# A change to a kernel

A Trainium2 kernel in raw Bass. Each change is traced through the code before it is run; then its result is given, and at the end why.

## The inputs

From the reference program:

~~~python
D_MODEL = 1024
BATCH = 1
SEQ = 1024
DEPTH = 1
DEC_BATCH = 8
DEC_SEQ = 1
PAST_LEN = 4096
PAGE_SIZE = 128
H_A = 4
DK_A = 32
DV_A = 2 * DK_A
W_A = H_A * DV_A
Q_BLOCK = 128
D_LRU = D_MODEL // 2
N_LRU_BLOCKS = 8
LRU_BLOCK = D_LRU // N_LRU_BLOCKS
CONV_W = 4
LRU_C = 8.0
H_C = 4
DH_C = 64
W_C = H_C * DH_C
DIL_PATTERNS = ((128, 1), (512, 4), (2048, 16))
MAX_WINDOW = 2048
D_MIX = W_A + D_LRU + W_C
SPLIT_SIZES = (W_A, W_A, W_A, W_A, D_LRU, D_LRU, W_C, W_C, W_C, W_C)
D_IN = sum(SPLIT_SIZES)
RMS_EPS = 1e-6
kernel_name = "hymba_diffattn_rglru_dilated_step"
_drawn_inputs = setup_inputs
def setup_inputs(seed: int = 0) -> dict:
    key = jax.random.key(seed)
    ks = jax.random.split(key, 26)
    n_pages = PAST_LEN // PAGE_SIZE
    n_used = DEC_BATCH * n_pages
    n_pool = n_used + max(1, n_used // 4)
    w_buf = min(MAX_WINDOW, PAST_LEN)
    page_table = jax.random.permutation(ks[0], n_pool)[:n_used].reshape(DEC_BATCH, n_pages).astype(jnp.int32)
    u = jax.random.uniform(ks[1], (DEPTH, D_LRU), jnp.float32, 0.9, 0.999)
    a0 = u ** (1.0 / LRU_C)
    lru_lambda = jnp.log(a0) - jnp.log1p(-a0)
    return {
        "x_prompt": _normal(ks[2], (BATCH, SEQ, D_MODEL)),
        "x_sample": _normal(ks[3], (DEC_BATCH, DEC_SEQ, D_MODEL)),
        "cache_a_k": _normal(ks[4], (DEPTH, n_pool, PAGE_SIZE, H_A, 2 * DK_A)),
        "cache_a_v": _normal(ks[5], (DEPTH, n_pool, PAGE_SIZE, H_A, DV_A)),
        "state_conv": _normal(ks[6], (DEPTH, DEC_BATCH, CONV_W - 1, D_LRU)),
        "state_lru": _normal(ks[7], (DEPTH, DEC_BATCH, D_LRU), 0.5),
        "cache_c_k": _normal(ks[8], (DEPTH, DEC_BATCH, w_buf, H_C, DH_C)),
        "cache_c_v": _normal(ks[9], (DEPTH, DEC_BATCH, w_buf, H_C, DH_C)),
        "page_table": page_table,
        "ln_pre": 1.0 + _normal(ks[10], (DEPTH, D_MODEL), 0.05),
        "ln_post": 1.0 + _normal(ks[11], (DEPTH, D_MODEL), 0.05),
        "w_in": _normal(ks[12], (DEPTH, D_MODEL, D_IN), D_MODEL ** -0.5),
        "w_out": _normal(ks[13], (DEPTH, D_MIX, D_MODEL), D_MIX ** -0.5),
        "lam_q1": _normal(ks[14], (DEPTH, DK_A), 0.1),
        "lam_k1": _normal(ks[15], (DEPTH, DK_A), 0.1),
        "lam_q2": _normal(ks[16], (DEPTH, DK_A), 0.1),
        "lam_k2": _normal(ks[17], (DEPTH, DK_A), 0.1),
        "subln_g": 1.0 + _normal(ks[18], (DEPTH, DV_A), 0.05),
        "conv_w": _normal(ks[19], (DEPTH, CONV_W, D_LRU), CONV_W ** -0.5),
        "conv_b": _normal(ks[20], (DEPTH, D_LRU), 0.01),
        "w_rgate": _normal(ks[21], (DEPTH, N_LRU_BLOCKS, LRU_BLOCK, LRU_BLOCK), LRU_BLOCK ** -0.5),
        "b_rgate": _normal(ks[22], (DEPTH, D_LRU), 0.01),
        "w_igate": _normal(ks[23], (DEPTH, N_LRU_BLOCKS, LRU_BLOCK, LRU_BLOCK), LRU_BLOCK ** -0.5),
        "b_igate": _normal(ks[24], (DEPTH, D_LRU), 0.01),
        "lru_lambda": lru_lambda,
    }
def setup_inputs(seed=0):
    import zlib
    import numpy as np
    out = dict(_drawn_inputs(seed))
    spreads = {}
    factors = {'lam_q1': 3.442,
     'lam_k1': 8.0,
     'lam_q2': 8.0,
     'lam_k2': 5.517,
     'b_rgate': 22.058,
     'b_igate': 8.0}
    for name, (base, spread) in spreads.items():
        noise = np.random.default_rng([zlib.crc32(name.encode()), seed]).standard_normal(out[name].shape)
        drawn = base * np.exp(spread * noise) if base else spread * noise
        out[name] = __import__('jax').numpy.asarray(drawn.astype(out[name].dtype))
    for name, factor in factors.items():
        out[name] = (out[name] * factor).astype(out[name].dtype)
    return out
~~~

## The kernel

This version passes the check below. Parts that the changes do not touch are left out, as marked.

~~~python
from contextlib import ExitStack
import concourse.bass as bass
from concourse import mybir
P = 128
S = 1024
NB = 8
SW = S + NB
D = 1024
KT = D // P
HA, DKA = 4, 32
HC, DHC = 4, 64
HCA = 2 * HA
W_BR = 256
DL = 512
PAGES, PAGE = 32, 128
QPP = P // PAGES
PPP = PAGE // QPP
CH = 4
NCH = PPP // CH
NK = NB * NCH
SCALE_A, SCALE_C = DKA ** -0.5, DHC ** -0.5
EPS = 1e-6
LAM_INIT = 0.2
NEG = -1.0e30
CW = SW // 3
F32, F32R = mybir.dt.float32, mybir.dt.float32r
I32, U32 = mybir.dt.int32, mybir.dt.uint32
ALU = mybir.AluOpType
ACT = mybir.ActivationFunctionType
AX = mybir.AxisListType.X
TILES = [("qa0", 0), ("qa1", 128), ("ka0", 256), ("ka1", 384), ("va0", 512), ("va1", 640),
# ... lines 32 to 35 left out
NAMES = [n for n, _ in TILES]
NT = len(TILES)
TI = {n: t for t, n in enumerate(NAMES)}
KEPT = ["qa0", "qa1", "qc0", "qc1", "ka0", "ka1", "kc0", "kc1", "xb0", "xb1", "xb2", "xb3"]
PASSING = [n for n in NAMES if n not in KEPT]
GATES = [n for n in NAMES if n[0] == "g"]
GATE_AT = {n: i for i, n in enumerate(GATES)}
MIX = ["qa0", "qa1", "xb0", "xb1", "xb2", "xb3", "qc0", "qc1"]
def mix_scale(n):
    return {"qa": 1.0, "qc": 0.5, "xb": 0.25}[n[:2]]
PSTEPS = NT * KT
K_FIRST, V_LAG = 1, 16
def k_step(n):
    return K_FIRST + 3 * n
def v_step(m):
    return k_step(m + V_LAG)
K_AT = {k_step(n): n for n in range(NK)}
V_AT = {v_step(m): m for m in range(NK)}
MAX_AT = {max(k_step(NCH * b + NCH - 1), 36 + b): b for b in range(NB)}
assert all(v_step(NCH * b) >= s + 11 for s, b in MAX_AT.items())
MAX_LAGS = {b: (1, 2, 3, 3, 4, 6) if b == NB - 1 else (4, 5, 8, 9, 12, 15) if b else (3, 4, 6, 7, 8, 10) for b in range(NB)}
TURN_AT, REDUCE_AT, SPREAD_AT, SUB_AT, EXP_AT, SUM_AT = ({s + MAX_LAGS[b][i]: b for s, b in MAX_AT.items()}
                                                        for i in range(6))
PICK_AT = {v_step(NCH * b + NCH - 1) + 4: b for b in range(NB)}
C_STEP = {(13 + b) * KT: b for b in range(NB)}
JOBS = [(8 * 1 + 2, "param", 0, 0), (8 * 1 + 5, "state", 0, 0),
        (8 * 4 + 1, "rows", 0, 0), (8 * 8 + 1, "rows", 1, 0), (8 * 12 + 1, "rows", 2, 0),
        (8 * 16 + 1, "rows", 3, 0), (8 * 16 + 3, "tail", 0, 0)]
for _n in ("ka0", "ka1", "va0", "va1", "vc0", "vc1", "kc0", "kc1"):
    for _h in range(2):
        JOBS.append((8 * (TI[_n] + 1) + 3 + 3 * _h, "turn", _n, _h))
for _s, _b in C_STEP.items():
    JOBS.append((_s + 13, "cpv", _b, 0))
JOBS.append((142, "sgate", 0, 0))
S_CONV, S_PRE, S_TANH, S_LOG, S_EXP, S_SQ, S_ROOT, S_H = (131, 133, 134, 137), 145, 148, 151, 154, 157, 161, (166, 168)
assert S_CONV[0] > KT * (TI["xb3"] + 1) and S_H[1] > KT * (TI["gb3"] + 1)
SPLIT_AT = [(NT - 7) * KT + 3, (NT - 6) * KT + 3, (NT - 3) * KT + 3, (NT - 3) * KT + 6]
JOBS.sort()
JOB_NO = {(k, a, h): i for i, (_, k, a, h) in enumerate(JOBS)}
JOB_AT = {s: i for i, (s, _, _, _) in enumerate(JOBS)}
TURNS = [j for j in JOBS if j[1] == "turn"]
assert len(JOB_AT) == len(JOBS)
NQ = S // P
UNITS = [(h, q) for h in range(HA + HC) for q in range(NQ)]
NU = len(UNITS)
LRU_AT = {1 + 11 * f: f for f in range(4)}
NORM_AT = {47: 0, 55: 1}
MIX_C_AT = 52
S_TAIL, S_NEW, S_A, S_MS, S_RMS, S_GA, S_C, S_MIXH, S_MIXL = 27, 28, range(30, 35), 35, 36, 37, range(38, 43), 43, 44
WO_AT = {41 + k: k for k in range(KT)}
YS_AT = {51 + i + i // 4: i for i in range(8)}
assert PSTEPS + 2 * S_TAIL > max(PICK_AT) and S_MIXL < min(YS_AT)
ITEMS = []
for _u in range(-1, NU):
    if _u + 1 < NU:
        ITEMS += [("s", _u + 1, c) for c in range(2 if UNITS[_u + 1][0] < HA else 1)]
    for _i in range(4):
        if _u - 2 - _i in LRU_AT:
            ITEMS += [("gate", LRU_AT[_u - 2 - _i], _i)]
    if _u - 2 in NORM_AT:
        ITEMS += [("norm", NORM_AT[_u - 2], 0)]
ITEM_NO = {it: i for i, it in enumerate(ITEMS)}
NS_BEFORE = [sum(x[0] == "s" for x in ITEMS[:i + 1]) for i in range(len(ITEMS))]
SCORE_NO = {it: NS_BEFORE[i] - 1 for it, i in ITEM_NO.items() if it[0] == "s"}
OTHER_NO = {it: i - NS_BEFORE[i] for it, i in ITEM_NO.items() if it[0] != "s"}
GROUPS = [(u, g) for u, (h, q) in enumerate(UNITS) for g in range(2 if q >= 4 else 1)]
GROUP_NO = {x: i for i, x in enumerate(GROUPS)}
def build(nc, a, o):
    with ExitStack() as ctx:
        def sem(name):
            return ctx.enter_context(nc.semaphore(name))
        top = [0]
        def at(name, shape, dt=F32):
            size = 4
            for n in shape[1:]:
                size *= n
            size = -(-size // 32) * 32
            t = nc.alloc_sbuf_tensor_at(name, shape, dt, offset=top[0])
            top[0] += size
            return t
        def dram(name, shape):
            return nc.dram_tensor(name, shape, F32, kind="Internal").ap()
# ... lines 118 to 122 left out
        QH, QL = [None, at("QH1", [P, S], F32R)], [None, at("QL1", [P, S], F32R)]
        KH, KL = [None, at("KH1", [P, S], F32R)], [None, at("KL1", [P, S], F32R)]
        v_a = at("v_a", [P, NQ, W_BR])
        E = [at(f"E{i}", [P, S]) for i in range(4)]
        T = [at(f"T{i}", [P, S]) for i in range(2)]
        PT = [at(f"PT{i}", [P, NQ, P]) for i in range(2)]
# ... lines 129 to 141 left out
        TMP = [at(f"TMP{i}", [P, SW]) for i in range(4)]
# ... lines 143 to 178 left out
        tile_of = {n: at(n, [P, SW]) for n in KEPT}
# ... lines 180 to 216 left out
        snat = at("snat", [NB, 16])
        ident = at("ident", [P, P])
        ones = at("ones", [P, P])
        bones = at("bones", [P, P])
        sel = at("sel", [P, 16])
        pageT = at("pageT", [P, NB], I32)
        quarter = at("quarter", [P, 1])
        index = at("index", [P, NB], U32)
        pT = at("pT", [P, 4, 8])
        sT = at("sT", [P, 4, 4 * NB])
        tail = rows[0][0:3, :]
        lam2 = at("lam2", [P, 2])
        neglam = at("neglam", [P, 1])
        eps = at("eps", [P, 1])
        ss = at("ss", [P, 16])
        rstd = at("rstd", [P, 16])
        yss = at("yss", [P, 16])
        yrs = at("yrs", [P, 16])
        gsub = at("gsub", [P, 1])
        c4 = at("c4", [P, 4])
        nc4 = at("nc4", [P, 4])
        sp = at("sp", [P, 6, 4])
        hb = at("hb", [P, 4, 2])
# ... lines 240 to 246 left out
        ps = ctx.enter_context(nc.psum_tensor("ps", [P, 8, 512], F32))
        flat = ps[:].rearrange("p b n -> p (b n)")
        MB, JB, RB, VB = 4, 5, 6, 7
# ... lines 250 to 311 left out
        picked, res_done = sem("picked"), sem("res_done")
        kc_used, mxc_done, mc_done = sem("kc_used"), sem("mxc_done"), sem("mc_done")
        mtc_done, mrc_done, mbc_done = sem("mtc_done"), sem("mrc_done"), sem("mbc_done")
        subc_done, exc_done, dsc_done = sem("subc_done"), sem("exc_done"), sem("dsc_done")
        picked_c, res_c_done = sem("picked_c"), sem("res_c_done")
        acc_zero = sem("acc_zero")
        split_done = sem("split_done")
        scored = sem("scored")
        score_read = sem("score_read")
        item_read = sem("item_read")
        exped = sem("exped")
        pd_done = sem("pd_done")
        turned = sem("turned")
        pt_out = sem("pt_out")
        attended, core_out = sem("attended"), sem("core_out")
        conv_done, lru_a, lru_om, lru_rt = sem("conv_done"), sem("lru_a"), sem("lru_om"), sem("lru_rt")
        lru_h, lru_mix = sem("lru_h"), sem("lru_mix")
        lru_sq = sem("lru_sq")
        lru_xi, lru_in, lru_last = sem("lru_xi"), sem("lru_in"), sem("lru_last")
# ... lines 331 to 343 left out
        NCONST = 19
        X_ORDER = Y_ORDER = [NQ] + list(range(NQ))
        PAST = cck.shape[1]
        C_ROWS = [slice(PAST - 128, PAST), slice(PAST - 512, PAST, 4), slice(0, PAST, 16)]
        def bank_of(t, c):
            return (3 * t + c) % 4
        def kind(t):
            n = NAMES[t]
            return "gate" if n[0] == "g" else ("v" if n[0] == "v" else "kept")
        def gate_no(t, c):
            return 3 * sum(kind(i) == "gate" for i in range(t)) + c + 1
        def slot_of(name):
            return PASSING.index(name) % 3
        def passing_free(eng, name):
            i = PASSING.index(name)
            if i >= 3:
                before = PASSING[i - 3]
                if before[0] == "v":
                    eng.wait_ge(job, JOB_NO["turn", before, 1] + 1)
                else:
                    n = sum(slot_of(g) == slot_of(before) for g in GATES[:GATE_AT[before] + 1])
                    eng.wait_ge(gate_out[slot_of(before)], 16 * n)
        def dest(t):
            n = NAMES[t]
            return tile_of[n] if n in tile_of else passing[slot_of(n)]
        EARLY_MIX = 2
        def pair_scored(p):
            u = UNITS.index((2 * p + 1, NQ - 1))
            return ITEM_NO["s", u, 1 if p < 2 else 0] + 1
        def keep_free(eng, it):
            i = ITEM_NO[it]
            if i >= 2:
                b = ITEMS[i - 2]
                if b[0] == "s":
                    eng.wait_ge(score_read, SCORE_NO[b] + 1)
                else:
                    eng.wait_ge(item_read, OTHER_NO[b] + 1)
        def score_bank(it):
            return flat[:, (ITEM_NO[it] % 2) * S:(ITEM_NO[it] % 2 + 1) * S]
        ALL_CHUNKS = 3 * NT
        NGATE = 3 * len(GATES)
        def stage1_over(eng):
            eng.wait_ge(proj, ALL_CHUNKS)
            eng.wait_ge(evac, ALL_CHUNKS)
            eng.wait_ge(gated, NGATE)
            eng.wait_ge(job_out, len(JOBS))
        def gates_stored(eng):
            for i in range(3):
                eng.wait_ge(gate_out[i], 16 * sum(slot_of(g) == i for g in GATES))
        def a_tail(eng):
            eng.wait_ge(res_done, NB)
            eng.wait_ge(res_c_done, NB)
        def y_before(i):
            return ys_raw[:] if i == 0 else flat[:, ((i - 1) % 3) * D:((i - 1) % 3 + 1) * D]
        block = ctx.enter_context(nc.Block())
        @block.sync
        def _(sp):
            n_const = [0]
            def load(dst, src, slow=False):
                sp.dma_start(dst, src, allow_slow_non_contiguous=slow).then_inc(consts_in, 16)
                n_const[0] += 1
            def load_x(i):
                if i >= 3:
                    sp.wait_ge(xn_done, i - 2)
                s = X_ORDER[i]
                src = x_d[s * P:(s + 1) * P, :] if s < NQ else xs_d
                n = P if s < NQ else NB
                sp.dma_start(xraw[i % 3][0:n, :], src).then_inc(x_in[i % 3], 16)
            def load_w(t):
                if t >= 2:
                    sp.wait_ge(wl_done, t - 1)
                c = TILES[t][1]
                sp.dma_start(wraw[t % 2][:], w_in[:, :, c:c + P]).then_inc(w_landed[t % 2], 16)
            pt = a["page_table"].rearrange("b j -> j b")
            load_x(0)
            sp.dma_start(ident[:], a["c_ident"]).then_inc(first_in, 16)
            sp.dma_start(g_pre[:], a["ln_pre"][0].partition_broadcast(P)).then_inc(first_in, 16)
            load_x(1)
# ... lines 422 to 457 left out
            def load_kc(b):
                for i, r in enumerate(C_ROWS):
                    sp.dma_start(kc[:, i, :], cck[b, r, :]).then_inc(kc_in, 16)
# ... lines 461 to 529 left out
            def load_wo(k):
                if k < 2:
                    sp.wait_ge(split_done, 16)
                else:
                    sp.wait_ge(wol_done, k - 1)
                sp.dma_start(wo_raw[k % 2], w_out[k]).then_inc(wo_in[k % 2], 16)
# ... lines 536 to 539 left out
            for u in range(NU + 1):
                h, q = UNITS[u] if u < NU else (8, 0)
                if u == UNITS.index((HA, 2)):
                    sp.wait_ge(scored, ITEM_NO["s", UNITS.index((HA, 1)), 0] + 1)
                    sp.wait_ge(split_done, 8)
                    sp.dma_start(v_c[:], nat_out["vc"]).then_inc(vc_nat_in, 16)
# ... lines 546 to 550 left out
                if u - 11 in LRU_AT:
                    f = LRU_AT[u - 11]
                    sp.wait_ge(lru_in, f + 1)
                    sp.dma_start(TMP[1][:], gate_d[GATE_AT[f"gb{f}"]]).then_inc(gate_in, 16)
                    sp.wait_ge(lru_last, f + 1)
                    sp.dma_start(lr_p[0, 0, f * P:(f + 1) * P].unsqueeze(1), w1[:, 10, f:f + 1],
                                 allow_slow_non_contiguous=True).then_inc(misc_out, 16)
                if u in NORM_AT:
                    p = NORM_AT[u]
                    if p == 0:
                        sp.wait_ge(lru_h, 4)
                    else:
                        sp.wait_ge(nrm_done, 1)
                    sp.dma_start(TMP[2][:], gate_d[GATE_AT[f"ga{p}"]]).then_inc(norm_gate_in, 16)
                if u == MIX_C_AT - 4:
                    sp.wait_ge(lru_h, 4)
                    sp.dma_start(TMP[3][:], gate_d[GATE_AT["gc0"]]).then_inc(c_gate_in[0], 16)
                if u - 4 in NORM_AT and NORM_AT[u - 4] == 1:
                    sp.wait_ge(scored, ITEM_NO["norm", 1, 0] + 1)
                    sp.dma_start(TMP[0][:], gate_d[GATE_AT["gc1"]]).then_inc(c_gate_in[1], 16)
            sp.wait_ge(mix_c, 1)
            sp.dma_start(g_post[:], a["ln_post"][0].partition_broadcast(P)).then_inc(gpost_in, 16)
            for f in range(4):
                sp.dma_start(lr_s[0].rearrange("b (f p) -> f p b", p=P)[f], w1[:, 11, NB * f:NB * (f + 1)],
                             allow_slow_non_contiguous=True).then_inc(misc_out, 16)
            sp.wait_ge(ml_done, 6)
            def load_res(i):
                if i >= 2:
                    sp.wait_ge(y_add, i - 1)
                s = Y_ORDER[i]
                src = x_d[s * P:(s + 1) * P, :] if s < NQ else xs_d
                sp.dma_start(x_res[i % 2][0:P if s < NQ else NB, :], src).then_inc(res_in[i % 2], 16)
            load_res(0)
            load_res(1)
            for i, s in enumerate(Y_ORDER):
                sp.wait_ge(y_add, i + 1)
                n = P if s < NQ else NB
# ... lines 588 to 598 left out
        def _(pool):
            n_link = [0]
            def link(ins):
                n_link[0] += 1
                ins.then_inc(pool_link, 1)
                pool.wait_ge(pool_link, n_link[0])
            def split_w(t):
                pool.wait_ge(wh_done, t + 1)
                if t >= 2:
                    pool.wait_ge(proj, 3 * (t - 1))
                pool.tensor_tensor(wl[t % 2][:], wraw[t % 2][:], wh[t % 2][:].bitcast(F32), ALU.subtract)\
                    .then_inc(wl_done, 1)
            def load_k(n):
                if n >= 3:
                    pool.wait_ge(k_used, n - 2)
                b, c = divmod(n, NCH)
                pool.indirect_dma_start(kbuf[n % 3][:].rearrange("p s d -> p (s d)"), None, ck,
                                        bass.IndirectOffsetOnAxis(ap=index[:, b:b + 1], axis=0),
                                        element_offset=c * CH * W_BR).then_inc(k_in[n % 3], 16)
            def load_v(m):
                if m >= 3:
                    pool.wait_ge(v_used, m - 2)
                b, c = divmod(m, NCH)
                pool.indirect_dma_start(vbuf[m % 3][:].rearrange("p s d -> p (s d)"), None, cv,
                                        bass.IndirectOffsetOnAxis(ap=index[:, b:b + 1], axis=0),
                                        element_offset=c * CH * W_BR).then_inc(v_in[m % 3], 16)
            def sample_events(step):
                n = K_AT.get(step - 1)
                if n is not None:
                    if n + 3 < NK:
                        load_k(n + 3)
                m = V_AT.get(step - 1)
                if m is not None and m + 3 < NK:
                    load_v(m + 3)
# ... lines 633 to 640 left out
            def split_pair(p, i):
# ... lines 642 to 650 left out
                if p >= 2 and i == 0:
                    pool.wait_ge(scored, pair_scored(p - 2))
                src = tile_of[(("qa0", "qa1", "qc0", "qc1"), ("ka0", "ka1", "kc0", "kc1"))[i // 2][p]][:, 0:S]
                high, low = ((QH, QL), (KH, KL))[i // 2]
# ... lines 655 to 667 left out
            for u in range(NU):
# ... lines 669 to 678 left out
                if u - 9 in LRU_AT:
                    f = LRU_AT[u - 9]
                    pool.wait_ge(lru_rt, f + 1)
                    pool.wait_ge(lru_xi, f + 1)
                    pool.tensor_tensor(TMP[2][:, 0:S], TMP[2][:, 0:S], TMP[1][:, 0:S], ALU.mult).then_inc(lru_in, 1)
                if u - 12 in LRU_AT:
                    f = LRU_AT[u - 12]
                    h = tile_of[f"xb{f}"]
                    pool.wait_ge(lru_last, f + 1)
                    pool.wait_ge(gate_in, 16 * (f + 1))
                    pool.tensor_tensor(h[:, 0:S], h[:, 0:S], TMP[1][:, 0:S], ALU.mult).then_inc(lru_mix, 1)
                if u in NORM_AT:
                    p = NORM_AT[u]
# ... lines 692 to 694 left out
                    if p:
                        pool.wait_ge(nrm_done, 1)
                    pool.tensor_tensor(TMP[0][:, 0:S], t[:, 0:S], t[:, 0:S], ALU.mult).then_inc(sq_done, 1)
                if u in WO_AT:
                    k = WO_AT[u]
# ... lines 700 to 702 left out
                if u == MIX_C_AT:
                    t = tile_of["qc0"]
                    pool.wait_ge(core_out, 6 * NQ)
                    pool.wait_ge(c_gate_in[0], 16)
                    pool.tensor_tensor(t[:, 0:S], t[:, 0:S], TMP[3][:, 0:S], ALU.mult).then_inc(mix_c, 1)
        @block.scalar
        def _(act):
            n_link = [0]
            def link(ins):
                n_link[0] += 1
                ins.then_inc(act_link, 1)
                act.wait_ge(act_link, n_link[0])
            def split_w(t):
                act.wait_ge(w_landed[t % 2], 16 * (t // 2 + 1))
                if t >= 2:
                    act.wait_ge(proj, 3 * (t - 1))
                act.activation(wh[t % 2][:], wraw[t % 2][:], ACT.Copy).then_inc(wh_done, 1)
            def x_high(i):
                s = X_ORDER[i]
                w = P if s < NQ else NB
                for h in range(2):
                    u = 2 * i + h
                    act.wait_ge(x_turned, u + 1)
                    src = ps[:, u % 5, 0:4 * w].rearrange("p (k n) -> p k n", n=w)
                    act.activation(xh[:, 4 * h:4 * h + 4, s * P:s * P + w], src, ACT.Copy).then_inc(xh_done, 1)
# ... lines 728 to 825 left out
            def exp_a(b):
                act.wait_ge(sub_done, b + 1)
                if b >= 2:
                    act.wait_ge(v_used, NCH * (b - 1))
                    act.wait_ge(ds_done, b - 1)
                act.activation(ex[b % 2][:], sc[b % 2][:], ACT.Exp, scale=SCALE_A).then_inc(ex_done, 1)
            for step in range(PSTEPS + 8):
# ... lines 833 to 859 left out
                if step == S_ROOT:
                    act.wait_ge(s_lru, 3)
                    act.activation(w1[:, 5, :], w1[:, 5, :], ACT.Sqrt).then_inc(s_lru_act, 1)
            def exps(u):
                h, q = UNITS[u]
                w = (q + 1) * P
                for c in range(2 if h < HA else 1):
                    k = SCORE_NO["s", u, c]
                    e = (2 * u + c) % 4
                    act.wait_ge(score_read, k + 1)
                    if u >= 2:
                        act.wait_ge(pd_done, u - 1)
                        act.wait_ge(turned, GROUP_NO[u - 2, 1 if UNITS[u - 2][1] >= 4 else 0] + 1)
                    act.activation(E[e][:, 0:w], T[k % 2][:, 0:w], ACT.Exp, bias=negmax[:, k % 4:k % 4 + 1], scale=-1.0,
                                   accum_out=den[:, u % 4, c:c + 1]).then_inc(exped, 1)
            def pt_evac(u):
                h, q = UNITS[u]
                for g in range(2 if q >= 4 else 1):
                    nb = min(4, q + 1 - 4 * g)
                    i = GROUP_NO[u, g]
                    act.wait_ge(turned, i + 1)
                    if u >= 2:
                        act.wait_ge(attended, u - 1)
                    act.activation(PT[u % 2][:, 4 * g:4 * g + nb, :],
                                   ps[:, 4 + i % 2, 0:nb * P].rearrange("p (k n) -> p k n", n=P), ACT.Copy)\
                       .then_inc(pt_out, 1)
            def core_evac(u):
                h, q = UNITS[u]
                r = 64 * (h % 2)
                act.wait_ge(attended, u + 1)
                d = tile_of[("qa0", "qa1", "qc0", "qc1")[h // 2]]
                act.wait_ge(split_done, 4 * (h // 2 + 1))
                act.activation(d[r:r + 64, q * P:(q + 1) * P], ps[r:r + 64, RB, 128:256],
                               ACT.Copy).then_inc(core_out, 1)
            def other_items(u):
                for i in range(4):
                    if u - 2 - i in LRU_AT:
                        f, w, k0 = LRU_AT[u - 2 - i], i // 2, (i % 2) * 512
                        it = ("gate", f, i)
                        act.wait_ge(scored, ITEM_NO[it] + 1)
                        if i == 0 and f >= 1:
                            act.wait_ge(lru_mix, f)
                        act.activation(TMP[1 + w][:, k0:k0 + 512], score_bank(it)[:, 0:512], ACT.Tanh,
                                       bias=hb[:, f, w:w + 1], scale=0.5).then_inc(item_read, 1)
                if u - 4 in LRU_AT:
                    f = LRU_AT[u - 4]
                    act.wait_ge(item_read, OTHER_NO["gate", f, 1] + 1)
                    act.activation(TMP[3][:, 0:S], TMP[1][:, 0:S], ACT.Exp, bias=c4[:, f:f + 1], scale=c4[:, f:f + 1])\
                       .then_inc(lru_a, 1)
                if u - 6 in LRU_AT:
                    f = LRU_AT[u - 6]
                    act.wait_ge(lru_a, 2 * f + 1)
                    act.activation(TMP[1][:, 0:S], TMP[1][:, 0:S], ACT.Tanh, bias=nc4[:, f:f + 1], scale=nc4[:, f:f + 1])\
                       .then_inc(lru_a, 1)
            def root_steps(u):
                if u - 8 in LRU_AT:
                    act.wait_ge(lru_om, LRU_AT[u - 8] + 1)
                    act.activation(TMP[1][:, 0:S], TMP[1][:, 0:S], ACT.Sqrt).then_inc(lru_rt, 1)
                if u - 3 in NORM_AT:
                    p = NORM_AT[u - 3]
                    act.wait_ge(scored, ITEM_NO["norm", p, 0] + 1)
                    act.activation(TMP[1][:, 0:S], score_bank(("norm", p, 0)), ACT.Sqrt, bias=eps[:, 0:1])\
                       .then_inc(item_read, 1)
            def sample_last(u):
                if u == S_NEW:
                    act.wait_ge(s_dve, 5)
                    act.activation(w1[:, 0, :].rearrange("p (b h) -> p b h", h=HC), m_c[:], ACT.Exp, scale=SCALE_C)
                    act.activation(ds_a[:], m_a[:], ACT.Exp, scale=SCALE_A).then_inc(s_act, 1)
                if u == S_RMS:
                    act.wait_ge(s_pe, 1)
                    act.activation(w1[:, 9, 0:16], ps[:, VB, 64:80], ACT.Sqrt, bias=eps[:, 0:1]).then_inc(s_act, 1)
                if u == S_MIXH:
                    act.wait_ge(smix, 1)
                    act.activation(sxh[:], w1[:, 6:8, :].rearrange("p a (k b) -> p (a k) b", b=NB), ACT.Copy)\
                       .then_inc(sxh_done, 1)
            def mix_high(k):
                n = MIX[k]
                if n[0] == "x":
                    act.wait_ge(lru_mix, k - 1)
                elif n[1] == "a":
                    act.wait_ge(nrm_done, k + 1)
                else:
                    act.wait_ge(mix_c, k - 5)
                act.activation(mh[:, k, NB:SW], tile_of[n][:, 0:S], ACT.Copy, scale=mix_scale(n)).then_inc(mh_done, 1)
            def split_wo(k):
                if k == 0:
# ... lines 946 to 953 left out
                if k >= 6:
                    act.wait_ge(scored, pair_scored(2))
                act.wait_ge(wo_in[k % 2], 16 * (k // 2 + 1))
                act.activation(wo[k][:, 0, :], wo_raw[k % 2], ACT.Copy).then_inc(woh_done, 1)
            stage1_over(act)
            for u in range(NU + 2):
# ... lines 960 to 967 left out
                if u == NU:
                    act.wait_ge(scored, len(ITEMS))
                    for k in range(EARLY_MIX):
                        mix_high(k)
# ... lines 972 to 1004 left out
        def _(dve):
            n_link = [0]
            def link(ins):
                n_link[0] += 1
                ins.then_inc(dve_link, 1)
                dve.wait_ge(dve_link, n_link[0])
# ... lines 1011 to 1015 left out
            def x_low(i):
                s = X_ORDER[i]
                w = P if s < NQ else NB
                for h in range(2):
                    u = 2 * i + h
                    dve.wait_ge(xh_done, u + 1)
                    src = ps[:, u % 5, 0:4 * w].rearrange("p (k n) -> p k n", n=w)
                    dve.tensor_tensor(xl[:, 4 * h:4 * h + 4, s * P:s * P + w], src,
                                      xh[:, 4 * h:4 * h + 4, s * P:s * P + w].bitcast(F32), ALU.subtract)\
                       .then_inc(xl_done, 1)
# ... lines 1026 to 1039 left out
            def gate_chunks(t):
                d = passing[slot_of(NAMES[t])]
                for c in range(3):
                    dve.wait_ge(evac, 3 * t + c + 1)
                    src = ps[:, bank_of(t, c), 0:CW]
                    part = d[:, c * CW:(c + 1) * CW]
                    if c == 2:
                        link(dve.scalar_tensor_tensor(out=us[:, t, :], in0=part[:, CW - NB:CW], scalar=1.0,
                                                      in1=src[:, CW - NB:CW], op0=ALU.add, op1=ALU.mult))
                    dve.scalar_tensor_tensor(out=part, in0=part, scalar=1.0, in1=src, op0=ALU.add, op1=ALU.mult)\
                       .then_inc(gated, 1)
            def new_scores(e):
                w, d = ((HCA, DKA), (HC, DHC))[e]
                dve.wait_ge(job_out, JOB_NO["rows", 2 * e, 0] + 1)
                r = rows[0]
                tmp = prod[0:NB, 0, :]
                if k_done[0]:
                    dve.wait_ge(k_used, k_done[0])
                link(dve.tensor_tensor(tmp, r[:, 0:W_BR], r[:, W_BR:2 * W_BR], ALU.mult))
                dve.tensor_reduce(snat[:, 8 * e:8 * e + w], tmp.rearrange("p (h d) -> p h d", d=d), AX, ALU.add)\
                   .then_inc(snat_done, 1)
                dve.wait_ge(snat_done, e + 1)
# ... lines 1062 to 1076 left out
            def row_max(b):
                dve.wait_ge(sn_in[0], 16)
                dve.wait_ge(k_used, NCH * (b + 1))
                link(dve.tensor_reduce(mx_a[:, b, :], sc[b % 2][:].rearrange("p s h -> p h s"), AX, ALU.max))
                dve.tensor_tensor(mx_a[:, b, :], mx_a[:, b, :], sn_a[:, b, :], ALU.max).then_inc(mx_done, 1)
            def reduce_max(b):
                dve.wait_ge(mt_done, b + 1)
                if b >= 1:
                    dve.wait_ge(mb_done, b)
                link(dve.tensor_reduce(rm_a[:], ps[0:HCA, MB, 256:256 + P], AX, ALU.max))
                dve.tensor_scalar(dg_a[:], ident[0:HCA, 0:HCA], rm_a[:, 0:1], None, ALU.mult).then_inc(mr_done, 1)
            def reduce_max_c(b):
                dve.wait_ge(mtc_done, b + 1)
                if b >= 1:
                    dve.wait_ge(mbc_done, b)
                link(dve.tensor_reduce(rm_c[:], ps[0:HC, MB, 384:384 + P], AX, ALU.max))
                dve.tensor_scalar(dg_c[:], ident[0:HC, 0:HC], rm_c[:, 0:1], None, ALU.mult).then_inc(mrc_done, 1)
            def subtract_max(b):
                dve.wait_ge(mb_done, b + 1)
                dve.tensor_copy(m_a[:, b, :], ps[:, MB, 48:48 + HCA]).then_inc(m_done, 1)
                dve.wait_ge(m_done, b + 1)
                dve.tensor_tensor(sc[b % 2][:], sc[b % 2][:], m_a[:, b, :].unsqueeze(1).to_broadcast([P, PPP, HCA]),
                                  ALU.subtract).then_inc(sub_done, 1)
            def sum_exps(b):
                dve.wait_ge(ex_done, b + 1)
                dve.tensor_reduce(ds_a[:, b, :], ex[b % 2][:].rearrange("p s h -> p h s"), AX, ALU.add)\
                   .then_inc(ds_done, 1)
# ... lines 1104 to 1154 left out
            def par(i):
                return pT[:, :, i:i + 1].to_broadcast([P, 4, NB])
# ... lines 1157 to 1232 left out
            def mask_scores(u):
# ... lines 1234 to 1238 left out
                for c in range(2 if h < HA else 1):
                    it = ("s", u, c)
                    k = SCORE_NO[it]
                    dve.wait_ge(scored, ITEM_NO[it] + 1)
                    if k >= 2:
                        dve.wait_ge(exped, k - 1)
                    dve.tensor_tensor_reduce(T[k % 2][:, 0:w], score_bank(it)[:, 0:w], mask[:, S - w:S], -scale, 3.0e38,
                                             ALU.add, ALU.min, negmax[:, k % 4:k % 4 + 1]).then_inc(score_read, 1)
            def probs(u):
# ... lines 1248 to 1258 left out
                else:
                    dve.tensor_scalar(e0[:, 0:w], e0[:, 0:w], rden[:, u % 4, 0:1], None, ALU.mult).then_inc(pd_done, 1)
            def conv(f, part):
                x, y = tile_of[f"xb{f}"], TMP[0]
                if f == 0 and part == 0:
                    gates_stored(dve)
                if f >= 1 and part == 0:
                    dve.wait_ge(lru_xi, f)
                    dve.wait_ge(scored, ITEM_NO["gate", f - 1, 3] + 1)
                if part == 0:
                    link(dve.tensor_scalar(y[:, 0:S], x[:, 0:S], pT[:, f, 3:4], pT[:, f, 4:5], ALU.mult, ALU.add))
# ... lines 1270 to 1337 left out
            for u in range(NU + 1):
# ... lines 1339 to 1345 left out
                sample_last(u)
                for part in range(2):
                    if u - part in LRU_AT:
                        conv(LRU_AT[u - part], part)
                if u - 6 in LRU_AT:
                    f = LRU_AT[u - 6]
                    dve.wait_ge(item_read, OTHER_NO["gate", f, 3] + 1)
                    dve.scalar_tensor_tensor(out=TMP[2][:, 0:S], in0=TMP[2][:, 0:S], scalar=1.0, in1=TMP[0][:, 0:S],
                                             op0=ALU.add, op1=ALU.mult).then_inc(lru_xi, 1)
                if u - 7 in LRU_AT:
                    f = LRU_AT[u - 7]
                    dve.wait_ge(lru_a, 2 * f + 2)
                    dve.wait_ge(lru_sq, f + 1)
                    dve.scalar_tensor_tensor(out=TMP[1][:, 0:S], in0=tile_of[f"xb{f}"][:, 0:S], scalar=1.0,
                                             in1=TMP[1][:, 0:S], op0=ALU.add, op1=ALU.mult).then_inc(lru_om, 1)
                if u - 10 in LRU_AT:
                    f = LRU_AT[u - 10]
                    h = tile_of[f"xb{f}"]
                    dve.wait_ge(lru_in, f + 1)
                    dve.tensor_tensor_scan(h[:, 0:S], TMP[3][:, 0:S], TMP[2][:, 0:S], 0.0, ALU.mult, ALU.add)\
                       .then_inc(lru_h, 1)
                    dve.wait_ge(lru_h, f + 1)
                    dve.tensor_scalar(w1[:, 10, f:f + 1], h[:, S - 1:S], 0.5, None, ALU.mult).then_inc(lru_last, 1)
                for i in range(4):
                    if u - 4 - i in NORM_AT:
                        p = NORM_AT[u - 4 - i]
                        part = TMP[1][:, i * 256:(i + 1) * 256]
                        dve.wait_ge(item_read, OTHER_NO["norm", p, 0] + 1)
                        link(dve.reciprocal(part, part))
                if u - 7 in NORM_AT:
                    p = NORM_AT[u - 7]
                    link(dve.scalar_tensor_tensor(out=TMP[1][:, 0:S], in0=TMP[1][:, 0:S], scalar=gsub[:, 0:1],
                                                  in1=tile_of[f"qa{p}"][:, 0:S], op0=ALU.mult, op1=ALU.mult))
                if u - 8 in NORM_AT:
                    p = NORM_AT[u - 8]
                    dve.wait_ge(norm_gate_in, 16 * (p + 1))
                    dve.scalar_tensor_tensor(out=tile_of[f"qa{p}"][:, 0:S], in0=TMP[1][:, 0:S],
                                             scalar=0.5 * (1.0 - LAM_INIT), in1=TMP[2][:, 0:S],
                                             op0=ALU.mult, op1=ALU.mult).then_inc(nrm_done, 1)
            for k, n in enumerate(MIX):
                if k == 0:
                    dve.wait_ge(attended, NU)
                if k == EARLY_MIX:
                    t = tile_of["qc1"]
                    dve.wait_ge(core_out, NU)
                    dve.wait_ge(c_gate_in[1], 16)
                    dve.tensor_tensor(t[:, 0:S], t[:, 0:S], TMP[0][:, 0:S], ALU.mult).then_inc(mix_c, 1)
                dve.wait_ge(mh_done, k + 1)
                if k == 6:
                    dve.wait_ge(mix_c, 2)
                dve.scalar_tensor_tensor(out=ml[:, k, NB:SW], in0=tile_of[n][:, 0:S], scalar=mix_scale(n),
                                         in1=mh[:, k, NB:SW].bitcast(F32), op0=ALU.mult, op1=ALU.subtract)\
                   .then_inc(ml_done, 1)
            dve.wait_ge(gpost_in, 16)
            for s in range(NQ + 1):
                n = P if s else NB
                y = y_sb[s % 2][0:n, :]
                dve.wait_ge(y_rt, s + 1)
                link(dve.reciprocal(yrs[0:n, s:s + 1], yrs[0:n, s:s + 1]))
                dve.scalar_tensor_tensor(out=y, in0=y_before(s), scalar=yrs[0:n, s:s + 1], in1=g_post[0:n, :],
                                         op0=ALU.mult, op1=ALU.mult).then_inc(y_nrm, 1)
# ... lines 1407 to 1410 left out
        def _(pe):
            pe.wait_ge(first_in, 32)
            def early_q():
                pe.wait_ge(wl_done, 2)
                pe.wait_ge(xl_done, 2)
                out = ps[0:NB, JB, 0:W_BR]
                for kt in range(KT):
                    pe.matmul(out, xh[:, kt, S:SW], wh_both[:, :, kt, :], start=(kt == 0), stop=False)
                    pe.matmul(out, xl[:, kt, S:SW], wh_both[:, :, kt, :], start=False, stop=False)
                    ins = pe.matmul(out, xh[:, kt, S:SW], wl_both[:, :, kt, :], start=False, stop=(kt == KT - 1))
                ins.then_inc(early, 1)
# ... lines 1422 to 1474 left out
            def results_free():
                for s_, n_ in zip((core_out, res_done, res_c_done), in_rb):
                    if n_:
                        pe.wait_ge(s_, n_)
            def maxima_free():
                for s_, n_ in zip((mr_done, m_done, mrc_done, mc_done), in_mb):
                    if n_:
                        pe.wait_ge(s_, n_)
            def pick_c(b):
                pe.wait_ge(job_out, JOB_NO["cpv", b, 0] + 1)
                results_free()
                in_rb[2] += 1
                pe.wait_ge(dsc_done, b + 1)
                for j in range(2):
                    pe.matmul(ps[:, RB, 32 + 4 * j:36 + 4 * j], acc_c[:, j * P:(j + 1) * P], sel[:, 8:12], start=True, stop=True)
                pe.matmul(ps[:, RB, 40:44], ones[:], ds_c[:, b, :], start=True, stop=True).then_inc(picked_c, 1)
            def pick(b):
                pe.wait_ge(acc_out, b + 1)
                results_free()
                in_rb[1] += 1
                pe.wait_ge(ds_done, b + 1)
                for j in range(2):
                    pe.matmul(ps[:, RB, 8 * j:8 * j + 8], acc[:, j * P:(j + 1) * P], sel[:, 0:8], start=True, stop=True)
                pe.matmul(ps[:, RB, 16:24], ones[:], ds_a[:, b, :], start=True, stop=True).then_inc(picked, 1)
            def turn_max(b):
                pe.wait_ge(mx_done, b + 1)
                maxima_free()
                in_mb[0] += 1
                pe.transpose(ps[0:HCA, MB, 256:256 + P], mx_a[:, b, :], ident[:]).then_inc(mt_done, 1)
            def spread_max(b):
                pe.wait_ge(mr_done, b + 1)
                maxima_free()
                in_mb[1] += 1
                pe.matmul(ps[:, MB, 48:48 + HCA], ones[0:HCA, :], dg_a[:], start=True, stop=True).then_inc(mb_done, 1)
            def turn_max_c(b):
                pe.wait_ge(mxc_done, b + 1)
                maxima_free()
                in_mb[2] += 1
                pe.transpose(ps[0:HC, MB, 384:384 + P], mx_c[:, b, :], ident[:]).then_inc(mtc_done, 1)
            def spread_max_c(b):
                pe.wait_ge(mrc_done, b + 1)
                maxima_free()
                in_mb[3] += 1
                pe.matmul(ps[:, MB, 56:56 + HC], ones[0:HC, :], dg_c[:], start=True, stop=True).then_inc(mbc_done, 1)
# ... lines 1519 to 1572 left out
            def scores(u):
# ... lines 1574 to 1579 left out
                for c in range(2 if h < HA else 1):
# ... lines 1581 to 1585 left out
                    for k0 in range(0, w, 512):
# ... lines 1587 to 1589 left out
                        ins = pe.matmul(out[:, ck_], ql[r, cq], kh[r, ck_], start=False, stop=True)
                    ins.then_inc(scored, 1)
            def turn(u):
                h, q = UNITS[u]
# ... lines 1594 to 1621 left out
            for u in range(-1, NU + 2):
# ... lines 1623 to 1628 left out
                for i in range(4):
                    if u - 2 - i in LRU_AT:
                        f, w, k0 = LRU_AT[u - 2 - i], i // 2, (i % 2) * 512
                        it = ("gate", f, i)
                        pe.wait_ge(conv_done, f + 1)
                        keep_free(pe, it)
                        pe.matmul(score_bank(it)[:, 0:512], bdiag[:, f, w, :], TMP[0][:, k0:k0 + 512],
                                  start=True, stop=True).then_inc(scored, 1)
                if u - 2 in NORM_AT:
                    it = ("norm", NORM_AT[u - 2], 0)
                    pe.wait_ge(sq_done, NORM_AT[u - 2] + 1)
                    keep_free(pe, it)
                    for k0 in (0, 512):
                        ins = pe.matmul(score_bank(it)[:, k0:k0 + 512], bones[:], TMP[0][:, k0:k0 + 512],
                                        start=True, stop=True)
                    ins.then_inc(scored, 1)
                if u == S_MS:
                    pe.wait_ge(acc_out, NB)
                    pe.wait_ge(s_dve, 6)
                    pe.matmul(ps[:, VB, 64:80], bones[:], w1[:, 8, 0:16], start=True, stop=True).then_inc(s_pe, 1)
                if u in YS_AT:
                    n, i = divmod(YS_AT[u], 4)
                    if n == 0 and i == 0:
                        pe.wait_ge(s_act, 5)
                        pe.wait_ge(sxl_done, 1)
# ... lines 1654 to 1682 left out
_INS = ["x_prompt", "x_sample", "cache_a_k", "cache_a_v", "state_conv", "state_lru", "cache_c_k", "cache_c_v",
        "page_table", "ln_pre", "ln_post", "w_in", "w_out", "lam_q1", "lam_k1", "lam_q2", "lam_k2", "subln_g",
        "conv_w", "conv_b", "w_rgate", "b_rgate", "w_igate", "b_igate", "lru_lambda"]
_OUTS = [(1, S, D), (NB, 1, D), (1, 1, S, HA, 64), (1, 1, S, HA, 64), (1, NB, 1, HA, 64), (1, NB, 1, HA, 64),
# ... lines 1687 to 1709 left out
def kernel(**inputs):
# ... lines 1711 to 1716 left out
    for name, arr in {**given, **_constants()}.items():
        arrays[f"in_{name}"] = arr
        aps[name] = nc.dram_tensor(f"in_{name}", arr.shape, mybir.dt.from_np(arr.dtype), kind="ExternalInput").ap()
    outs = [nc.dram_tensor(f"out_{i}", list(s), F32, kind="ExternalOutput").ap() for i, s in enumerate(_OUTS)]
# ... lines 1721 to 1724 left out
~~~

## The check

Each version is built for the chip and then run in the instruction-level simulator with its race detector on. The run must end, and the outputs must be finite and agree with the reference within bounds. A version can fail by a data race, a semaphore race, a deadlock, NaN or inf, wrong values, a read of memory that it has not written, or a refusal by the build. The simulator fills memory that was never written with NaN and refuses most reads of bytes that still belong to an earlier tile. The race detector takes semaphore waits and drains, with what follows from them, as order. Queue order serves between TensorE's matmuls and transposes, except in the row-tile case below; on another engine it does not order a compute instruction's write after an earlier compute instruction's read, whatever the distance. It also counts as data races, when nothing orders them, two engines on one PSUM bank and 32-partition quadrant, reads included; two matmuls from different row tiles of one tiling mode into one bank and quadrant; and two Pool instructions in which different Q7 cores both read or both write the same 16 partitions, the cores being counted from each operand's start partition. A wait on an engine's compute instruction covers its earlier compute instructions. Most reads of SBUF or PSUM bytes last written under another tensor's name are refused, padding included.

## Change 1, to the kernel above

~~~diff
--- before.py
+++ after.py
@@ -93,11 +93,14 @@
         if _u - 2 - _i in LRU_AT:
             ITEMS += [("gate", LRU_AT[_u - 2 - _i], _i)]
     if _u - 2 in NORM_AT:
-        ITEMS += [("norm", NORM_AT[_u - 2], 0)]
+        ITEMS += [("ms", NORM_AT[_u - 2], 0)]
+    if _u - 5 in NORM_AT:
+        ITEMS += [("norm", NORM_AT[_u - 5], 0)]
 ITEM_NO = {it: i for i, it in enumerate(ITEMS)}
 NS_BEFORE = [sum(x[0] == "s" for x in ITEMS[:i + 1]) for i in range(len(ITEMS))]
 SCORE_NO = {it: NS_BEFORE[i] - 1 for it, i in ITEM_NO.items() if it[0] == "s"}
-OTHER_NO = {it: i - NS_BEFORE[i] for it, i in ITEM_NO.items() if it[0] != "s"}
+OTHERS = [it for it in ITEMS if it[0] in ("gate", "ms")]
+OTHER_NO = {it: i for i, it in enumerate(OTHERS)}
 GROUPS = [(u, g) for u, (h, q) in enumerate(UNITS) for g in range(2 if q >= 4 else 1)]
 GROUP_NO = {x: i for i, x in enumerate(GROUPS)}
 def build(nc, a, o):
@@ -227,6 +230,7 @@
         tail = rows[0][0:3, :]
         lam2 = at("lam2", [P, 2])
         neglam = at("neglam", [P, 1])
+        rs = at("rs", [P, 2 * NQ])
         eps = at("eps", [P, 1])
         ss = at("ss", [P, 16])
         rstd = at("rstd", [P, 16])
@@ -318,7 +322,7 @@
         split_done = sem("split_done")
         scored = sem("scored")
         score_read = sem("score_read")
-        item_read = sem("item_read")
+        item_read, norm_read, rs_done = sem("item_read"), sem("norm_read"), sem("rs_done")
         exped = sem("exped")
         pd_done = sem("pd_done")
         turned = sem("turned")
@@ -376,6 +380,8 @@
                 b = ITEMS[i - 2]
                 if b[0] == "s":
                     eng.wait_ge(score_read, SCORE_NO[b] + 1)
+                elif b[0] == "norm":
+                    eng.wait_ge(norm_read, b[1] + 1)
                 else:
                     eng.wait_ge(item_read, OTHER_NO[b] + 1)
         def score_bank(it):
@@ -566,7 +572,7 @@
                     sp.wait_ge(lru_h, 4)
                     sp.dma_start(TMP[3][:], gate_d[GATE_AT["gc0"]]).then_inc(c_gate_in[0], 16)
                 if u - 4 in NORM_AT and NORM_AT[u - 4] == 1:
-                    sp.wait_ge(scored, ITEM_NO["norm", 1, 0] + 1)
+                    sp.wait_ge(scored, ITEM_NO["ms", 1, 0] + 1)
                     sp.dma_start(TMP[0][:], gate_d[GATE_AT["gc1"]]).then_inc(c_gate_in[1], 16)
             sp.wait_ge(mix_c, 1)
             sp.dma_start(g_post[:], a["ln_post"][0].partition_broadcast(P)).then_inc(gpost_in, 16)
@@ -916,10 +922,9 @@
                     act.wait_ge(lru_om, LRU_AT[u - 8] + 1)
                     act.activation(TMP[1][:, 0:S], TMP[1][:, 0:S], ACT.Sqrt).then_inc(lru_rt, 1)
                 if u - 3 in NORM_AT:
-                    p = NORM_AT[u - 3]
-                    act.wait_ge(scored, ITEM_NO["norm", p, 0] + 1)
-                    act.activation(TMP[1][:, 0:S], score_bank(("norm", p, 0)), ACT.Sqrt, bias=eps[:, 0:1])\
-                       .then_inc(item_read, 1)
+                    it = ("ms", NORM_AT[u - 3], 0)
+                    act.wait_ge(scored, ITEM_NO[it] + 1)
+                    act.activation(rs[:], score_bank(it)[:, 0:2 * NQ], ACT.Sqrt, bias=eps[:, 0:1]).then_inc(item_read, 1)
             def sample_last(u):
                 if u == S_NEW:
                     act.wait_ge(s_dve, 5)
@@ -1366,19 +1371,19 @@
                        .then_inc(lru_h, 1)
                     dve.wait_ge(lru_h, f + 1)
                     dve.tensor_scalar(w1[:, 10, f:f + 1], h[:, S - 1:S], 0.5, None, ALU.mult).then_inc(lru_last, 1)
-                for i in range(4):
-                    if u - 4 - i in NORM_AT:
-                        p = NORM_AT[u - 4 - i]
-                        part = TMP[1][:, i * 256:(i + 1) * 256]
-                        dve.wait_ge(item_read, OTHER_NO["norm", p, 0] + 1)
-                        link(dve.reciprocal(part, part))
+                if u - 4 in NORM_AT:
+                    dve.wait_ge(item_read, OTHER_NO["ms", NORM_AT[u - 4], 0] + 1)
+                    dve.reciprocal(rs[:], rs[:]).then_inc(rs_done, 1)
+                if u - 6 in NORM_AT:
+                    p = NORM_AT[u - 6]
+                    it = ("norm", p, 0)
+                    dve.wait_ge(scored, ITEM_NO[it] + 1)
+                    dve.scalar_tensor_tensor(out=TMP[1][:, 0:S], in0=tile_of[f"qa{p}"][:, 0:S], scalar=gsub[:, 0:1],
+                                             in1=score_bank(it), op0=ALU.mult, op1=ALU.mult).then_inc(norm_read, 1)
                 if u - 7 in NORM_AT:
                     p = NORM_AT[u - 7]
-                    link(dve.scalar_tensor_tensor(out=TMP[1][:, 0:S], in0=TMP[1][:, 0:S], scalar=gsub[:, 0:1],
-                                                  in1=tile_of[f"qa{p}"][:, 0:S], op0=ALU.mult, op1=ALU.mult))
-                if u - 8 in NORM_AT:
-                    p = NORM_AT[u - 8]
                     dve.wait_ge(norm_gate_in, 16 * (p + 1))
+                    dve.wait_ge(norm_read, p + 1)
                     dve.scalar_tensor_tensor(out=tile_of[f"qa{p}"][:, 0:S], in0=TMP[1][:, 0:S],
                                              scalar=0.5 * (1.0 - LAM_INIT), in1=TMP[2][:, 0:S],
                                              op0=ALU.mult, op1=ALU.mult).then_inc(nrm_done, 1)
@@ -1635,12 +1640,20 @@
                         pe.matmul(score_bank(it)[:, 0:512], bdiag[:, f, w, :], TMP[0][:, k0:k0 + 512],
                                   start=True, stop=True).then_inc(scored, 1)
                 if u - 2 in NORM_AT:
-                    it = ("norm", NORM_AT[u - 2], 0)
+                    it = ("ms", NORM_AT[u - 2], 0)
                     pe.wait_ge(sq_done, NORM_AT[u - 2] + 1)
                     keep_free(pe, it)
-                    for k0 in (0, 512):
-                        ins = pe.matmul(score_bank(it)[:, k0:k0 + 512], bones[:], TMP[0][:, k0:k0 + 512],
+                    for q in range(NQ):
+                        ins = pe.matmul(score_bank(it)[:, 2 * q:2 * q + 2], TMP[0][:, q * P:(q + 1) * P], bones[:, 0:P:64],
                                         start=True, stop=True)
+                    ins.then_inc(scored, 1)
+                if u - 5 in NORM_AT:
+                    it = ("norm", NORM_AT[u - 5], 0)
+                    pe.wait_ge(rs_done, NORM_AT[u - 5] + 1)
+                    keep_free(pe, it)
+                    for q in range(NQ):
+                        ins = pe.transpose(score_bank(it)[:, q * P:(q + 1) * P],
+                                           rs[:, 2 * q:2 * q + 2].unsqueeze(2).to_broadcast([P, 2, 64]), ident[:])
                     ins.then_inc(scored, 1)
                 if u == S_MS:
                     pe.wait_ge(acc_out, NB)
~~~

### Trace

1. Hunks in order.
   - `ITEMS`: the old "norm" item is renamed "ms" (at `_u - 2`), and a new "norm" item is added at `_u - 5`.
   - `OTHER_NO` now numbers only gate and ms items.
   - New SBUF tile `rs` [128, 16], 64 bytes per partition.
   - New semaphores `norm_read` and `rs_done`.
   - `keep_free` gains a norm branch.
   - The sync queue's wait before the gc1 load into `TMP[0]` now names ms 1.
   - ScalarE: Sqrt of 16 PSUM columns into `rs`.
   - VectorE: reciprocal of `rs` at u-4, a product reading PSUM into `TMP[1]` at u-6, and the gated product moved from u-8 to u-7.
   - TensorE: eight 2-column matmuls (ms), then eight transposes (norm).

2. Item numbering. `NORM_AT` is {47, 55}, so ms is issued at u = 49 and 57, and norm at u = 52 and 60. `ITEMS` runs `_u` from -1 to 63, and for each `_u` lists scores, gates, ms, norm. TensorE issues its printed blocks in that same order, with scores(u+1) at its head in the omitted lines. The gates end at 34+5 = 39. `OTHERS` therefore holds 16 gates (0 to 15), ms 0 as 16 and ms 1 as 17. ScalarE increments `item_read` for the gates, then at u = 50 and 58. Counts 17 and 18 match. Each norm increments `scored` once, and `len(ITEMS)` grows by two, which agrees.

3. Does the ms matmul compute the old quantity? Before, out[i,n] = sum_k bones[k,i]·TMP0[k,n]. Now `lhsT` is a 128-column block of `TMP[0]` and `rhs` is `bones[:, 0:P:64]`, columns 0 and 64. The output is [128 positions, 2 halves], the block sum for each 64-row half, provided `bones` is constant inside a block. `_constants` is left out, but the name, the sample path's use of it before Sqrt, and the 64-wide heads fit. Both operands are fp32 in SBUF, 128 partitions. Eight `start=True` matmuls share one bank in disjoint columns. Each clears bits but no data (the Trainium skill's PSUM page), and none accumulates across matmuls, so values 2q and 2q+1 survive.

4. Transpose. `rs[:, 2q:2q+2].unsqueeze(2).to_broadcast([P, 2, 64])` has 128 columns, column j·64+r being rs[n, 2q+j]. Its transpose puts rs[n, 2q+j] at row j·64+r, column q·128+n, which is the old 1/rms layout. Is the broadcast legal as a stationary operand? Partition comes from dim 0 with a whole-row step, and the later dims are steps 1 and 0 along the partition. `wh_both[:, :, kt, :]` shows multi-dim operands against a flat output on the moving side only. The Trainium skill does not say whether the transpose builder wants two dimensions. This stays a residual risk of refusal. Output dtype is fp32, same as the input. Four transposes fill each of the two banks, each output within one bank.

5. Norm 0 at u = 52. Nearby items are s52, s53, norm 0, s54, s55, one chunk each since h = 6. Norm 0's `keep_free` waits on `score_read` of s52, which had the same parity and bank pair. s55 waits on `norm_read` 1. Its reader is VectorE at u = 53, one trip after the issue, the same spacing as the old ScalarE read (49 to 50). s54 waits only on s53.

6. Could that circle? The VectorE reciprocal at 51 waits for `item_read` 17, from ScalarE at 50, which waits for ms at TensorE 49. TensorE at 52 waits for `rs_done` 1. VectorE at 53 waits for norm at TensorE 52. TensorE at 54 waits for `norm_read`. Each wait points to an earlier trip of another engine. The placement of mask, exps and turn is in omitted lines, but the new waits carry the same one-trip slack as the old chain. Second norm: 57, 58, 59, 60, 61, then s63 at u = 62 waits for `norm_read` 2. VectorE's loop reaches 64, so u = 61 and 62 both run. Pool at u = 55 needs `nrm_done` 1, now given at 54. No cycle appears.

7. `TMP[1]` before the u = 53 write. The last LRU user is Pool's product with f = 3 at u = 46, and the gate load before it. VectorE no longer waits on a ScalarE write of `TMP[1]`. The wait on `scored` for norm 0 covers the earlier ms 0, which TensorE issued after `sq_done` 1. Pool issued that after `lru_mix` 4, and a wait covers earlier instructions. Ordered. For p = 1, the write at u = 61 follows the read at u = 54 on the same queue. Queue order alone is not enough, but `scored` of norm 1 implies `sq_done` 2, for which Pool waited on `nrm_done` 1. That closes it.

8. `rs`. ScalarE's rewrite for p = 1 must follow VectorE's reciprocal 0 and TensorE's transposes 0. Its wait on `scored` of ms 1 covers the norm 0 transposes, which themselves waited on `rs_done` 1. Reciprocal after Sqrt is closed by `item_read`, transpose after reciprocal by `rs_done`. All 16 columns are written before being read.

9. `qa{p}` and `TMP[2]`. The VectorE product reads `qa{p}` after `scored`, hence after Pool's squaring. The overwrite of `qa{p}` waits on `norm_read` p+1, covering both the `TMP[1]` write and the `qa` read, and on `norm_gate_in` for `TMP[2]`. The removed `link` calls are replaced by these waits. The scale 0.5·(1-LAM_INIT) and `gsub` remain.

10. `TMP[0]`. Only the ms matmuls read the squares. The gc1 load waits for ms 1, and Pool's second square is behind `nrm_done` 1, which follows norm 0 and so ms 0. Closed.

11. Operand rules and banks. The VectorE product has one PSUM tensor input, within the PSUM page's limit of one. ScalarE reads 16 columns of the first bank of an item's pair, and TensorE's next write there is s52, behind `item_read` 17. The y stage reuses these banks in omitted lines; s63 already followed `norm_read` 2, so norm reads are covered on TensorE's own queue. `norm_read` and `rs_done` have one incrementing engine each. Space grows by 64 bytes and the total cannot be formed.

12. Weighing. Values, counts, orderings and item reuse agree. The riskiest data access is the VectorE write of `TMP[1]` at u = 53, closed by `dve.wait_ge(scored, ITEM_NO[it] + 1)` through `sq_done`. The main doubt left is whether the builder accepts a three-dimensional broadcast in `pe.transpose`. The forecast is a pass.

Verdict before the run: it passes the check (chance of passing: 85 in 100).

### Result

The version was refused by the build.

~~~text
AssertionError: matmul: the stationary operand (lhsT) lowers to [[16, 128], [1, 2], [0, 64]], which must be a [K, M] pattern with exactly one free dimension (got 3 dims including the partition dim); slice or rearrange lhsT so its free dims merge (the compiler back end: "RHS AP can only have one free dimension")
  line 1734, in kernel: build(nc, aps, outs)
  line 1415, in build: @block.tensor
  line 1655, in _: ins = pe.transpose(score_bank(it)[:, q * P:(q + 1) * P],
~~~

## Trying a fix

Step 4 names this fault as its residual risk. In `[[16, 128], [1, 2], [0, 64]]`, 16 is a row of `rs`, 128 its partitions, and 2 and 64 the broadcast's unmergeable free dimensions. The 128 columns must lie in SBUF; idle `TMP[1]` can hold them.

~~~diff
--- before.py
+++ after.py
@@ -1374,5 +1374,7 @@
                 if u - 4 in NORM_AT:
                     dve.wait_ge(item_read, OTHER_NO["ms", NORM_AT[u - 4], 0] + 1)
-                    dve.reciprocal(rs[:], rs[:]).then_inc(rs_done, 1)
+                    link(dve.reciprocal(rs[:], rs[:]))
+                    dve.tensor_copy(TMP[1][:, 0:S].rearrange("p (a r) -> p a r", r=64),
+                                    rs[:].unsqueeze(2).to_broadcast([P, 2 * NQ, 64])).then_inc(rs_done, 1)
                 if u - 6 in NORM_AT:
                     p = NORM_AT[u - 6]
@@ -1653,6 +1655,5 @@
                     keep_free(pe, it)
                     for q in range(NQ):
-                        ins = pe.transpose(score_bank(it)[:, q * P:(q + 1) * P],
-                                           rs[:, 2 * q:2 * q + 2].unsqueeze(2).to_broadcast([P, 2, 64]), ident[:])
+                        ins = pe.transpose(score_bank(it)[:, q * P:(q + 1) * P], TMP[1][:, q * P:(q + 1) * P], ident[:])
                     ins.then_inc(scored, 1)
                 if u == S_MS:
~~~

Each stationary block now has one free dimension, with unchanged values. The copy into `TMP[1]` follows `item_read`, hence `sq_done`, behind `lru_mix` 4 or `nrm_done` 1. The product overwrites it after `scored` covers the transposes, and `rs_done` protects `rs`. No space is added. The new risks are a left-out use of `TMP[1]`, a refused broadcast copy and a fault hidden until now; a pass remains likely. Chance of passing: 88 in 100.

The patched version passed the check.

The run confirms that the build accepts both the broadcast copy and the one-dimensional operand, and that the outputs agree; the patched version was not run on a chip. The patch cures the fault for the check. It gives up transposing straight from `rs`: two copies fill `TMP[1]` two trips before the product. The try's "must lie in SBUF" is too strong: one step-0 dimension of 64 per half was not tried. The wait for `lru_mix` 4 that the try names stands in left-out lines. In print, `sq_done` comes from Pool's squaring at u = 47, and a wait on it also covers Pool's last LRU gate product, at u = 46.

## Why change 1 failed

Outside the DoubleRow modes, a stationary operand of `matmul` or `transpose` must have exactly one free dimension after merging, and two dimensions of more than one element each merge only if the outer step equals inner step times inner count. Here that is 1 against 0·64 = 0. The limit of one free dimension comes from the message, and the merging condition from the arithmetic of steps and counts. Before the change `bones[:]`, one plain dimension, was stationary in the norm matmuls, and `TMP[0]` was the moving side.

On a chip. The build refuses this version, so no program exists and nothing reaches a chip.

The trace in hindsight. Step 4 reached the exact operand, gave its later steps as 1 and 0, and asked whether the builder "wants two dimensions". It left this as a "residual risk of refusal", and step 12 still forecast a pass at 85. The step judged legality by partition addressing, which does not settle how many free dimensions the stationary side may have.

The step had itself observed that `wh_both[:, :, kt, :]` has several dimensions "on the moving side only". The printed stationary operands, such as `xh[:, kt, S:SW]`, `bdiag[:, f, w, :]` and `acc[:, j * P:(j + 1) * P]`, all have one free dimension. The new operand was the first of its kind in print, which should have lowered the chance. The message then gave the limit.

Steps 2, 5 and 6, on item numbers and trips, hold. The patched version keeps those numbers and passed. Steps 7 and 8 describe `TMP[1]` and `rs` before the patch, which adds a write of `TMP[1]` at u = 51 and 59 and makes the copy the last reader of `rs`.

To carry over. When a change feeds a `matmul` or `transpose` a broadcast or rearranged stationary operand, write out its [step, count] pairs and check that the free dimensions merge into one. A step-0 inner dimension under a step-1 outer one does not merge.
